# A change to a kernel

A Trainium2 kernel in raw Bass. Each change is traced through the code before it is run; then its result is given, and at the end why.

## The inputs

From the reference program:

~~~python
D_MODEL = 1024
BATCH = 1
SEQ = 256
DEPTH = 2
MEM_LEN = 256
MLA_HEADS = 8
MLA_NOPE = 64
MLA_ROPE = 32
MLA_V = 64
Q_LORA = 384
KV_LORA = 256
ROPE_THETA = 10000.0
Q_BLOCK = 128
HG_HEADS = 4
HG_KDIM = 128
HG_VDIM = 128
HG_CHUNK = 64
MEM_HEADS = 4
MEM_HDIM = 128
D_FF = 2816
N_BRANCH = 3
NORM_EPS = 1e-6
MLA_QK = MLA_NOPE + MLA_ROPE
HG_K = HG_HEADS * HG_KDIM
HG_V = HG_HEADS * HG_VDIM
MEM_W = MEM_HEADS * MEM_HDIM
IN_SPLITS = (Q_LORA, KV_LORA, MLA_ROPE, HG_K, HG_K, HG_V, HG_V, MEM_W, N_BRANCH * D_MODEL)
D_IN = sum(IN_SPLITS)
PLE_DIM = 256
NEG_INF = -1e30
NUM_BUCKETS = 32
MAX_DISTANCE = 128
A_HEADS = 4
A_HEAD_DIM = 64
A_QBLOCK = 128
B_HEADS = 8
B_GROUPS = 2
B_REP = B_HEADS // B_GROUPS
B_HEAD_DIM = 64
B_CMP_LEN = 32
B_CMP_STRIDE = 16
B_CMP_HIDDEN = 256
B_SEL_BLOCK = 64
B_SEL_TOPK = 16
B_WINDOW = 512
B_QBLOCK = 64
B_SEL_FORCE = 1e6
C_HEADS = 8
C_GROUPS = 2
C_REP = C_HEADS // C_GROUPS
C_HEAD_DIM = 64
C_WINDOW = 128
C_QBLOCK = 128
def setup_inputs(seed=0):
    out = dict(first_inputs(seed))
    for name, value in second_inputs(seed + 1).items():
        if name != "x":
            out[name + "_2"] = value
    return out
def setup_inputs(seed=0):
    import zlib
    import numpy as np
    out = dict(_drawn_inputs(seed))
    spreads = {}
    factors = {'ffn1_norm': 4.054,
     'mix_norm': 3.247,
     'q_lat_norm': 8.0,
     'kv_lat_norm': 8.0,
     'hg_out_norm': 6.089,
     'mem_norm': 8.0,
     'ffn2_norm': 4.488,
     'diff_subln_2': 2.749,
     'nsa_cmp_pos_2': 2.927,
     'swa_sinks_2': 8.0}
    for name, (base, spread) in spreads.items():
        noise = np.random.default_rng([zlib.crc32(name.encode()), seed]).standard_normal(out[name].shape)
        drawn = base * np.exp(spread * noise) if base else spread * noise
        out[name] = jnp.asarray(drawn.astype(out[name].dtype))
    for name, factor in factors.items():
        out[name] = (out[name] * factor).astype(out[name].dtype)
    return out
~~~

## The kernel

This version passes the check below. Parts that the changes do not touch are left out, as marked.

~~~python
import numpy as np
import concourse.bass as bass
from concourse import mybir
from concourse.alu_op_type import AluOpType as ALU
from contextlib import ExitStack
REGION_WORDS = 26420
TAIL = 24880
FP = mybir.dt.float32
FR = mybir.dt.float32r
I32 = mybir.dt.int32
ACT = mybir.ActivationFunctionType
AX = mybir.AxisListType
P = 128
T = 256
NT = T // P
D = 1024
DK = D // P
FF = 2816
FK = FF // P
DEPTH = 2
EPS = 1e-6
NEG = -1e30
MLA_H, NOPE, ROPE = 8, 64, 32
QK = NOPE + ROPE
Q_LORA, KV_LORA = 384, 256
HG_H, CHUNK = 4, 64
MEM_H = 4
LEVELS = 8
A_H = 4
N_CMP, CMP_STRIDE, CMP_LEN = 15, 16, 32
BUCKETS, BIAS_H = 32, 20
LAM_INIT = [0.8 - 0.6 * float(np.exp(-0.3 * l)) for l in range(DEPTH)]
TURN = (6.28125, 0.001934051513671875, 2.0 * float(np.pi) - 6.28125 - 0.001934051513671875)
BANKS = 8
BIAS_WRITES, BIAS_READS = 8, 4
# ... lines 36 to 42 stand in the diff
C_Q, C_KV, C_KR, C_HQ, C_HF, C_HI, C_HG, C_MQ, C_GATE = 0, 384, 640, 672, 1184, 1696, 2208, 2720, 3232
(D_AQ, D_AK, D_AV, D_BQ, D_BKC, D_BVC, D_BKS, D_BVS, D_BKW, D_BVW, D_BG, D_CQ, D_CK, D_CV,
 D_GATE) = (0, 512, 1024, 1536, 2048, 2176, 2304, 2432, 2560, 2688, 2816, 2840, 3352, 3480, 3608)
def blocks(qt):
    return min(N_CMP, ((qt + 1) * P - CMP_LEN) // CMP_STRIDE + 1)
class Tally:
    def __init__(self):
        self.n = {}
    def add(self, name, k=1):
        before = self.n.get(name, 0)
        self.n[name] = before + k
        return before
def constants():
    parts, at, n = [], {}, 0
    def put(name, a):
        nonlocal n
        full = np.zeros((P, a.shape[1]), np.float32)
        full[:a.shape[0]] = a
        parts.append(full)
        at[name] = n
        n += a.shape[1]
    put("ident", np.eye(P, dtype=np.float32))
    put("ones", np.ones((P, P), np.float32))
    s, t = np.arange(P)[:, None], np.arange(P)[None, :]
    put("pair0", (s == t).astype(np.float32))
    for l in range(LEVELS - 1):
        put(f"pair{l + 1}", ((s >> (l + 1) == t >> (l + 1)) & (s >> l & 1 == 0) & (t >> l & 1 == 1)).astype(np.float32))
    j = np.arange(2 * P)[None, :]
    put("causal", np.where(s - j + P >= 0, 0.0, NEG).astype(np.float32))
    swap = np.zeros((P, ROPE), np.float32)
    for i in range(ROPE // 2):
        swap[64 + ROPE // 2 + i, i] = -1.0
        swap[64 + i, ROPE // 2 + i] = 1.0
    put("swap", swap)
    freq = np.zeros((P, 1), np.float32)
    inv = (np.float32(10000.0) ** (-np.arange(0, ROPE, 2, dtype=np.float32) / np.float32(ROPE))).astype(np.float32)
    freq[64:96, 0] = np.concatenate([inv, inv])
    put("freq", freq)
    i = np.arange(2 * T)
    d = 255 - i
    m = np.maximum(d, 0)
    half = BUCKETS // 2
    large = half + (np.log(np.maximum(m, 1).astype(np.float32) / np.float32(half)) / np.float32(np.log(P / half))
                    * np.float32(BUCKETS - half)).astype(np.int32)
    bucket = np.where(m < half, m, np.minimum(large, BUCKETS - 1))
    hot = np.zeros((BUCKETS + 2, 2 * T), np.float32)
    hot[bucket, i] = 1.0
    hot[BUCKETS] = np.where(d < 0, NEG, 0.0)
    hot[BUCKETS + 1] = np.where((d >= P), NEG, 0.0)
    put("hot", hot)
    rows = np.zeros((2, BIAS_H), np.float32)
    rows[0] = 1.0
    rows[1, 12:] = 1.0
    mask_rows = np.zeros((P, BIAS_H), np.float32)
    mask_rows[BUCKETS:BUCKETS + 2] = rows
    put("mask_rows", mask_rows)
    put("eps", np.full((P, 1), EPS, np.float32))
    put("sees", (np.arange(P) >= CMP_LEN - 1).astype(np.float32)[:, None])
    return np.concatenate(parts, axis=1), at
def constant_places():
    return constants()[1]
VECS = {}
def pack_vectors(v):
    parts, n = [], 0
    def put(name, a):
        nonlocal n
        a = np.asarray(a, np.float32)
        full = np.zeros((P, a.shape[1]), np.float32)
        full[:a.shape[0]] = a
        parts.append(full)
        VECS[name] = n
        n += a.shape[1]
    def cols(a):
        return np.asarray(a).reshape(-1, P).T
    for l in range(DEPTH):
        for name in ("ffn1_norm", "mix_norm", "q_lat_norm", "kv_lat_norm", "hg_out_norm", "mem_norm", "ffn2_norm"):
            put(f"{name}{l}", cols(v[name][l]))
        for k in range(4):
            put(f"norm_g{l}{k}", cols(v["norm_g_2"][l, k]))
        put(f"subln{l}", cols(v["diff_subln_2"][l]))
# ... lines 123 to 131 left out
class Plan:
    def __init__(self):
# ... lines 134 to 138 left out
        self.place = []
        self.before = []
        self.after = []
# ... lines 142 to 147 left out
        self.words = []
# ... lines 149 to 162 left out
    def slab(self, last, dmas=1, split=False, words=SLOT, places=BASE, pooled=False):
        s = len(self.slab_last)
        place = min(places, key=self.free_at)
        before = self.latest[place]
        self.latest[place] = s
        self.place.append(place)
        self.before.append(before)
        self.after.append(self.idle_from[place])
# ... lines 171 to 173 left out
        self.words.append(words)
# ... lines 175 to 180 left out
    def slabs(self, name, per_slab, dmas=1, split=False, words=SLOT, places=BASE):
# ... lines 182 to 184 left out
        for n in per_slab:
            self.total += n
            self.slab(self.total - 1 if n else self.total, dmas, split, words, places)
# ... lines 188 to 239 left out
def make_plan():
    pl = Plan()
    def ffn(name, places, mixed=False):
# ... lines 243 to 245 left out
        for q in range(DK // 2):
            for t, kt in enumerate(PARTS):
# ... lines 248 to 250 left out
                pl.slabs(name + ".out", [2 if t == len(PARTS) - 1 else 0], split=True, words=kt * 256, places=over)
# ... lines 252 to 259 left out
    for l in range(DEPTH):
# ... lines 261 to 263 left out
        for i, (c, width, n) in enumerate(WIN1):
            pl.slabs(L + f"win{i}", [n], split=c != C_KR, words=DK * width, places=MIX if i > 2 else BASE)
# ... lines 266 to 269 left out
            if i >= PAIRS_AFTER:
                pl.products(L + f"pairs{i - PAIRS_AFTER}", 2)
        if l == 0:
            pl.products("bias", 1)
        pl.slabs(L + "uq", [4, 4], places=MIX)
        pl.products(L + f"pairs{LEVELS}", 1)
        pl.slabs(L + "uk", [8], places=MIX)
        pl.slabs(L + "uv", [2], places=MIX)
        pl.products(L + "swap", 5)
        pl.products(L + "hg.o", 2)
        pl.slabs(L + "hg.gate0", [2] * 2, split=True)
        pl.products(L + "hg.norm", 2)
        pl.slabs(L + "hg.gate1", [2] * 2, split=True)
        pl.slabs(L + "hg.out", [4, 4])
        attention(L + "mla", "mla")
        pl.products(L + "mem.norm", 1)
        pl.idle(3)
        pl.slabs(L + "mla.out", [4, 4], split=True, places=SIDE)
        pl.slabs(L + "mem.kv", [2] * 4, split=True, places=SIDE)
        pl.idle(5)
        attention(L + "mem", "mem", ENDS)
        pl.idle(4)
        pl.slabs(L + "mem.out", [4, 4], split=True, places=ENDS)
        pl.slabs(L + "wout", [2] * 2, places=FEED_1)
        pl.slabs(L + "wout", [2] * 2, split=True, places=FEED_1)
        ffn(L + "ffn2", FEED_1)
    for l in range(DEPTH):
        L = f"2.{l}."
        ffn(L + "ffn1", FEED_2, mixed=True)
        pl.idle(6, 7)
        for i, (kind, _, width, n) in enumerate(WIN2):
            places = MIX if i > 2 else BASE
            pl.slabs(L + f"win{i}", [n], dmas={"pairs": 4, "keys": 2, "values": 2}.get(kind, 1),
                     split=kind not in ("gate", "kv"), words=DK * width, places=places)
            if kind == "shift":
                pl.twice.append(len(pl.slab_last) - 1)
            if i == 0:
                pl.products(L + "mix.norm", 1)
            if i in CMP_AFTER:
                pl.slabs(L + f"cmp{CMP_AFTER[i]}", [1], places=MIX)
            if i in TURN_AFTER:
                pl.products(L + f"turn{TURN_AFTER.index(i)}", 1)
            if i == CMP2_AFTER:
                pl.slabs(L + "cmp.out", [2], dmas=2, places=MIX)
        attention(L + "A", "A")
        pl.products(L + "C.early0", 1)
        pl.products(L + "A.norm", 2)
        pl.slab_first[L + "C.early"] = len(pl.slab_last)
        pl.products(L + "C.early1", EARLY - 1)
        for m in range(0, EARLY - 1, 2):
            pl.slab(pl.first[L + "C.early1"] + m, split=True, pooled=True)
        pl.slabs(L + "A.out", [4, 4], split=True)
        attention(L + "B", "B")
        pl.idle(3)
        pl.slabs(L + "B.out", [4, 4], dmas=2, places=SIDE)
        attention(L + "C", "C", SIDE)
        pl.idle(4)
        pl.slabs(L + "C.out", [4, 4], dmas=2, places=SIDE)
        pl.slabs(L + "wout", [2] * 2, places=FEED_2)
        pl.slabs(L + "wout", [2] * 2, split=True, places=FEED_2)
        ffn(L + "ffn2", FEED_2)
        pl.slabs(L + "ple.p", [8], places=FEED_2)
        pl.products(L + "ple.norm", 1)
        pl.slabs(L + "ple.gate", [2] * 4, split=True, places=FEED_2)
    pl.products("2.final.norm", 1)
    return pl
def build(nc, w, vec_places, out, scratch_rows):
    pl = make_plan()
    first, slab_first = pl.first, pl.slab_first
    cst = constant_places()
    n_cst, n_vec = w["cst"].shape[1], w["vec"].shape[1]
    block1 = [f"1.{l}." for l in range(DEPTH)]
    block2 = [f"2.{l}." for l in range(DEPTH)]
    ctx = ExitStack()
    with ctx:
        def sb(name, shape, dt=FP):
            return ctx.enter_context(nc.sbuf_tensor(name, shape, dt))
        def sem(name):
            return ctx.enter_context(nc.semaphore(name))
        cst_sb = sb("cst_sb", [P, n_cst])
# ... lines 350 to 356 stand in the diff
            raw.append(sb(f"RAW{i}", [P, SLOT]))
            low.append(nc.alloc_sbuf_tensor_at(f"WL{i}", [P, SLOT], FR, offset=at))
            high.append(sb(f"WH{i}", [P, SLOT], FR))
        V = sb("V", [P, T])
        RSTD = sb("RSTD", [P, T])
        COS = sb("COS", [P, T])
        SIN = sb("SIN", [P, T])
        SILU = sb("SILU", [P, 2, T])
        TMP = sb("TMP", [P, 2, 512])
        LB = sb("LB", [P, 6, HG_H])
        LAM = sb("LAM", [P, 6, DEPTH])
        TAB = sb("TAB", [P, BIAS_H])
        RCOL = sb("RCOL", [P, NT])
# ... lines 370 to 375 stand in the diff
        def region(*shape):
            n = int(np.prod(shape))
            a = REGION[:, used[0]:used[0] + n]
            used[0] += n
            assert used[0] <= REGION_WORDS, used[0]
            if len(shape) == 2:
                return a.rearrange("p (a b) -> p a b", b=shape[1])
            if len(shape) == 3:
                return a.rearrange("p (a b c) -> p a b c", b=shape[1], c=shape[2])
            if len(shape) == 4:
                return a.rearrange("p (a b c d) -> p a b c d", b=shape[1], c=shape[2], d=shape[3])
            return a
        def overlay(name, shape, at, dt=FR):
            return nc.alloc_sbuf_tensor_at(name, shape, dt, offset=region_base + 4 * at)
        for i, at in OVERLAYS.items():
            raw.append(overlay(f"RAW{i}", [P, SLOT], at, FP))
            low.append(overlay(f"WL{i}", [P, SLOT], at))
            high.append(overlay(f"WH{i}", [P, SLOT], at + SLOT))
        HH, HL = overlay("HH", [P, FK, T], 0), overlay("HL", [P, FK, T], FK * T)
        OTH, OTL = overlay("OTH", [P, 4, T], 2 * DK * T), overlay("OTL", [P, 4, T], TAIL)
        MH, ML = overlay("MH", [P, DK, T], 5120), overlay("ML", [P, DK, T], 8192)
        NAH, NAL = overlay("NAH", [P, 4, T], 12336), overlay("NAL", [P, 4, T], 13360)
        MEMH, MEML = overlay("MEMH", [P, DK, T], TAIL - 2 * DK * T), overlay("MEML", [P, DK, T], TAIL - DK * T)
        HF = U[:, 0:2, :]
        ACC, SQX = U[:, DK - 1, :], U[:, DK - 2, :]
        ACC_2, SQX_2 = U[:, DK - 3, :], U[:, DK - 4, :]
        used[0] = 0
        GATE = region(DK, T)
        MRG = region(DK, T)
        OT = region(4, T)
        PT = region(3, 2, 512)
        S = region(3, 2, 2, 260)
        both = used[0]
        used[0] = both - 3 * 2 * 2 * 260 - 2 * 2 * 512
        MK, MV = region(4, T), region(NT, 512)
        used[0] = both - 2 * 2 * 2 * 260
        Z, HK = region(HG_H * T), region(HG_H * T)
        used[0] = both
        CQ, CKV = region(3, T), region(2, T)
        QH, KH = region(MLA_H, T), region(MLA_H, T)
        latent_at = used[0]
        VM = region(NT, 512)
        MQ = region(4, T)
        LAT = TMP[:, 1, T:2 * T]
        LATENT_SQ = REGION[:, latent_at:latent_at + 5 * T].rearrange("p (k t) -> p k t", t=T)
        memory_at = used[0]
        HQ, HGT, VH = region(HG_H, T), region(HG_H, T), region(NT, 512)
        MEM_SQ = REGION[:, memory_at:memory_at + DK * T].rearrange("p (k t) -> p k t", t=T)
        GS = region(HG_H * T)
        HG_SQ = GS.rearrange("p (k t) -> p k t", t=T)
        HX = region(2, HG_H * T)
        MEM = HX.rearrange("p a (b t) -> p (a b) t", t=T)
        assert used[0] == TAIL
        AT = region(HG_H, 3, P)
        RESET = REGION[:, used[0] - HG_H * 3 * P:used[0] - HG_H * 3 * P + HG_H * T]
        KR = SILU
        used[0] = both
        AQ, AK, AV = region(4, T), region(4, T), region(NT, 512)
        BQ, CQ2 = region(4, T), region(4, T)
        KC2, VC2 = region(2, T), region(2, T)
        BKS, BKW, CK2 = region(T), region(T), region(T)
        BV, CV2 = region(NT, 2 * P), region(NT, P)
        BVS, BVW = BV[:, :, 0:P], BV[:, :, P:2 * P]
        BG = region(NT, 24)
        BLK = region(16, 30)
        GY, HID, HID2 = region(2, 30), region(2, 30), region(2, 30)
        BLK2 = region(16, 30)
        KCMP, VCMP = region(16), region(2, 64)
        WIN = region(BIAS_H, T)
        CS = region(3, 2, 16)
        PLE = MRG
        PIN = region(2, T)
        ps = ctx.enter_context(nc.psum_tensor("ps", [P, BANKS, 512], FP))
        ROWS = sb("ROWS", [P, 512])
        product_done = sem("product_done")
        evicted = [sem(f"evicted{b}") for b in range(BANKS)]
        weights_in = [sem(f"weights_in{i}") for i in range(PLACES)]
        inputs_in = sem("inputs_in")
        constants_read = sem("constants_read")
        gains_in = sem("gains_in")
        x_in = [sem(f"x_in{i}") for i in range(2)]
        x_squared = sem("x_squared")
        mem_in = sem("mem_in")
        mem_step = sem("mem_step")
        mem_high = sem("mem_high")
        mem_low = sem("mem_low")
        layer_in = sem("layer_in")
        windows_in = sem("windows_in")
        scratch_out = sem("scratch_out")
        result_out = sem("result_out")
        setup_done = sem("setup_done")
        angle_ready = sem("angle_ready")
        rope_ready = sem("rope_ready")
        squares_ready = sem("squares_ready")
        sum_ready = sem("sum_ready")
        weights_high = sem("weights_high")
        weights_low = sem("weights_low")
        weights_low_pool = sem("weights_low_pool")
        early_opened = sem("early_opened")
        u_full = sem("u_full")
        u_high = sem("u_high")
        u_low = sem("u_low")
        hidden_high = sem("hidden_high")
        hidden_low = sem("hidden_low")
        hidden_full = sem("hidden_full")
        gate_done = sem("gate_done")
        ple_added = sem("ple_added")
        ple_opened = sem("ple_opened")
        part_read = sem("part_read")
        mean_ready = sem("mean_ready")
        rstd_ready = sem("rstd_ready")
        normed = sem("normed")
        hidden_ready = sem("hidden_ready")
        max_ready = sem("max_ready")
        exp_done = sem("exp_done")
        probs_ready = sem("probs_ready")
        merged_ready = sem("merged_ready")
        merged_high = sem("merged_high")
        merged_low = sem("merged_low")
        roped = sem("roped")
        hg_vec = sem("hg_vec")
        hg_act = sem("hg_act")
        pair_ready = sem("pair_ready")
        keys_ready = sem("keys_ready")
        hg_opened = sem("hg_opened")
        hg_scaled = sem("hg_scaled")
        pairs_summed = sem("pairs_summed")
        result_ready = sem("result_ready")
        blocks_ready = sem("blocks_ready")
        opened = sem("opened")
        gelu_vec = sem("gelu_vec")
        gelu_act = sem("gelu_act")
        vec_step = sem("vec_step")
        act_step = sem("act_step")
        block = ctx.enter_context(nc.Block())
        def sums(kind, i, b, keys):
            if kind == "B":
                return CS[:, i % 3, :, keys] if b == 0 else S[:, i % 3, b - 1, :, keys]
            return S[:, i % 3, 0, :, keys]
        def early_gate(m):
            return SILU[:, m, :] if m < 2 else PIN[:, m - 2, :]
        def hidden_rows(kv):
# ... lines 518 to 532 left out
        def wait_weights(eng, s):
            eng.wait_ge(weights_in[pl.place[s]], pl.slab_in[s])
        def slot(s, kt, width):
            return raw[pl.place[s]][:, 0:kt * width].rearrange("p (k n) -> p k n", n=width)
        def once(s, order, **n):
            return raw[pl.place[s]][:, SLOT // 2:SLOT].rearrange(order, **n)
# ... lines 539 to 542 left out
        def raw_ap(s):
            if s in pl.twice:
                return once(s, "p (b d) -> p b d", d=64).unsqueeze(2).broadcast_to([P, SLOT // P, 2, 64])
            return raw[pl.place[s]][:, 0:pl.words[s]]
# ... lines 547 to 551 left out
        def part_high(s):
            return high[pl.place[s]][:, 0:pl.words[s]]
        def part_low(s):
            return low[pl.place[s]][:, 0:pl.words[s]]
# ... lines 556 to 567 left out
        def _(sp):
# ... lines 569 to 585 left out
            def load(s, *pairs):
                room(s)
                for dst, src in pairs:
                    sp.dma_start(dst, src).then_inc(weights_in[pl.place[s]], 16)
# ... lines 590 to 614 left out
            for l, L in enumerate(block1):
                ffn(L + "ffn1", w["w_ffn1_in"][l], w["w_ffn1_out"][l])
                for i, (c, n, _) in enumerate(WIN1):
# ... lines 618 to 635 left out
            for l, L in enumerate(block2):
                ffn(L + "ffn1", w["ffn1_wi_2"][l], w["ffn1_wo_2"][l])
                wi = w["w_in_2"][l]
                for i, (kind, c, n, _) in enumerate(WIN2):
# ... lines 640 to 685 left out
        def _(pool):
# ... lines 687 to 691 left out
            for l, L in enumerate(block1):
# ... lines 693 to 702 left out
                for i, half in enumerate((4, 2, 1)):
# ... lines 704 to 706 left out
                if l == 0:
                    wait_evicted(pool, first["bias"])
                    _, _, f, _, _ = attention_numbers(first[L + "mla"], "mla")
                    for part, n in enumerate((f[0], f[4], first[L + "mem.kv"], first[L + "mem.out"])):
# ... lines 711 to 725 left out
            for l, L in enumerate(block2):
# ... lines 727 to 733 left out
        def _(pe):
# ... lines 735 to 737 left out
            UP = (UH, UL)
            def product(n, groups, after=None):
                wait_room(pe, n)
                for o, terms in groups:
                    for i, (a, b) in enumerate(terms):
                        last = nc.tensor.matmul(o, a, b, start=i == 0, stop=i == len(terms) - 1)
                last.then_inc(product_done, 1)
            def feature(wp, ap, kt, cols):
                (wh, wl), (ah, al) = wp, ap
                return [t for k in range(kt) for t in ((wh[:, k, cols], ah[:, k, :]), (wh[:, k, cols], al[:, k, :]),
                                                       (wl[:, k, cols], ah[:, k, :]))]
            def token(wp, ap, kt, cols, tt):
                (wh, wl), (ah, al) = wp, ap
                q = slice(tt * P, (tt + 1) * P)
                return [t for k in range(kt) for t in ((ah[:, k, q], wh[:, k, cols]), (ah[:, k, q], wl[:, k, cols]),
                                                       (al[:, k, q], wh[:, k, cols]))]
            def product_first(n, s, groups):
                wait_room(pe, n)
                u = tally.add("u", DK)
                pe.wait_ge(weights_high, pl.split[s] + 1)
                for j, (o, (wh, wl), cols) in enumerate(groups):
                    for i, (a, b) in enumerate(((wh, UH), (wl, UH), (wh, UL))):
                        if j == 0 and i == 1:
                            wait_split(pe, s)
                        for k in range(DK):
                            if j == 0 and i != 1:
                                pe.wait_ge(u_high if i == 0 else u_low, u + k + 1)
                            last = nc.tensor.matmul(o, a[:, k, cols], b[:, k, :], start=i == 0 and k == 0, stop=i == 2 and k == DK - 1)
                last.then_inc(product_done, 1)
            def opening(n, s, u):
                wh, wl = parts(s, DK, 256)
                for side in range(2):
                    wait_room(pe, n + side)
                pe.wait_ge(weights_high, pl.split[s] + 1)
                for k in range(DK):
                    pe.wait_ge(u_high, u + k + 1)
                    for side in range(2):
                        nc.tensor.matmul(bank(n + side, 0, T), wh[:, k, side * P:(side + 1) * P], UH[:, k, :], start=k == 0, stop=False)
                wait_split(pe, s)
                for side in range(2):
                    for k in range(DK):
                        nc.tensor.matmul(bank(n + side, 0, T), wl[:, k, side * P:(side + 1) * P], UH[:, k, :], start=False, stop=False)
                for k in range(DK):
                    pe.wait_ge(u_low, u + k + 1)
                    for side in range(2):
                        last = nc.tensor.matmul(bank(n + side, 0, T), wh[:, k, side * P:(side + 1) * P], UL[:, k, :], start=False, stop=k == DK - 1)
                        if k == DK - 1:
                            last.then_inc(product_done, 1)
            def u_parts():
                pe.wait_ge(u_low, tally.add("u", DK) + DK)
            def norm(n, squares, kt):
                pe.wait_ge(squares_ready, tally.add("squares_ready") + 1)
                tally.add("normed", kt)
                product(n, [(bank(n, 0, T), [(ones, squares[:, k, :]) for k in range(kt)])])
            def norm_x(n, tiles=DK, columns=False):
                tally.add("normed", tiles)
                pe.wait_ge(sum_ready, tally.add("sum_ready") + 1)
                wait_room(pe, n)
                nc.tensor.matmul(bank(n, 0, T), ones, ACC, start=True, stop=False)
                pe.wait_ge(squares_ready, tally.add("squares_ready") + 1)
                last = nc.tensor.matmul(bank(n, 0, T), ones, SQX, start=False, stop=True)
                if n == first["2.0.ffn1.norm"]:
                    pe.wait_ge(squares_ready, tally.add("squares_ready") + 1)
                    last = nc.tensor.matmul(bank(n, T, 2 * T), ones, ACC_2, start=True, stop=True)
                if columns:
                    for tt in range(NT):
                        q = slice(tt * P, (tt + 1) * P)
                        for i, a in enumerate((ACC, SQX)):
                            last = nc.tensor.matmul(bank(n, T + tt, T + tt + 1), a[:, q], ones[:, 0:1], start=i == 0, stop=i == 1)
                last.then_inc(product_done, 1)
            def ffn(name):
                s0, p0 = slab_first[name + ".in"], first[name + ".in"]
                u = tally.add("u", DK)
                hidden = tally.add("hidden", FK)
                for j in range(FK):
                    s = s0 + j
                    wh, wl = parts(s, DK, 256)
                    if j == 0:
                        opening(p0, s, u)
                    else:
                        wait_split(pe, s)
# ... lines 819 to 826 stand in the diff
                    if j == 0:
                        pe.wait_ge(constants_read, 16)
                        norm_x(first[name + ".norm"], 0)
                s = slab_first[name + ".out"]
                for q in range(DK // 2):
                    n = first[name + ".out"] + 2 * q
                    k0 = 0
                    for t, kt in enumerate(PARTS):
                        wh, wl = parts(s, kt, 256)
                        wait_split(pe, s)
                        for side in range(2):
                            if t == 0:
                                wait_room(pe, n + side)
                            for k in range(kt):
                                if q == side == 0:
                                    pe.wait_ge(hidden_low, hidden + k0 + k + 1)
                                for a, b in ((wh, HH), (wl, HH), (wh, HL)):
                                    last = nc.tensor.matmul(bank(n + side, 0, T), a[:, k, side * P:(side + 1) * P], b[:, k0 + k, :],
                                                            start=k0 + k == 0 and a is wh and b is HH, stop=k0 + k == FK - 1 and b is HL)
                            if t == len(PARTS) - 1:
                                last.then_inc(product_done, 1)
                        if t < len(PARTS) - 1:
                            last.then_inc(part_read, 1)
                        k0 += kt
                        s += 1
            def halves(name, kt, act, waits):
                for n in waits:
                    wait_evicted(pe, n)
                for i in range(2):
                    s = slab_first[name] + i
                    (wait_weights if pl.split[s] is None else wait_split)(pe, s)
                    for m in range(4):
                        n = first[name] + 4 * i + m
                        product(n, [(bank(n, 0, T),
                                     feature(parts(s, kt, 512), act, kt, slice(m * P, (m + 1) * P)) if pl.split[s] is not None else
                                     [(slot(s, kt, 512)[:, k, m * P:(m + 1) * P], act[:, k, :]) for k in range(kt)])])
            def project_out(name):
                merged = tally.add("merged_ready", DK)
                for i in range(4):
                    s = slab_first[name] + i
                    if i >= 2:
                        wait_split(pe, s)
                        pe.wait_ge(merged_low, merged + DK)
                        for m in range(2):
                            n = first[name] + 2 * i + m
                            product(n, [(bank(n, 0, T), feature(parts(s, DK, 256), (MH, ML), DK, slice(m * P, (m + 1) * P)))])
                        continue
                    wait_weights(pe, s)
                    for m in range(2):
                        n = first[name] + 2 * i + m
                        wait_room(pe, n)
                        for k in range(DK):
                            if i == m == 0:
                                pe.wait_ge(merged_ready, merged + k + 1)
                            last = nc.tensor.matmul(bank(n, 0, T), slot(s, DK, 256)[:, k, m * P:(m + 1) * P], MRG[:, k, :],
                                                    start=k == 0, stop=k == DK - 1)
                        last.then_inc(product_done, 1)
            def quarters(name, act, count=4):
                for i in range(count):
                    s = slab_first[name] + i
                    (wait_split if act is UP else wait_weights)(pe, s)
                    for m in range(2):
                        n = first[name] + 2 * i + m
                        cols = slice(m * P, (m + 1) * P)
                        product(n, [(bank(n, 0, T), feature(parts(s, DK, 256), act, DK, cols) if act is UP else
                                     [(slot(s, DK, 256)[:, k, cols], act[:, k, :]) for k in range(DK)])])
            def tokens(n, parts, act, kt):
                product(n, [(o, [(act[:, k, tt * P:(tt + 1) * P], wk(k)) for k in range(kt)]) for o, wk, tt in parts])
            def early_product(n, s, m):
                wait_split(pe, s)
                product(n, [(bank(n, 0, T), feature(parts(s, DK, 256), UP, DK, slice(m % 2 * P, (m % 2 + 1) * P)))])
            def attention(name, kind, scores, values):
                units, n_s, n_t, n_b = ATTN[kind]
                s, t, f, o, _ = attention_numbers(first[name], kind)
                base = tally.add("probs_ready", units)
                for step in range(-3, units):
                    for i in transposed(kind, step):
                        pe.wait_ge(probs_ready, base + i + 1)
                        qt = i % 2
                        for b in range(n_t):
# ... lines 907 to 910 left out
                            for g in range(groups):
                                for k, (k0, kn) in enumerate(keys):
# ... lines 913 to 918 left out
                    if step + 3 < units:
                        for b, groups in enumerate(scores(step + 3)):
                            if n_s == n_b:
                                n = s[step + 3] + b
                                product(n, [(bank(n)[:, g * T:g * T + k.shape[-1]], [(q, k)]) for g, (q, k) in enumerate(groups)])
                            else:
                                for g, (q, k) in enumerate(groups):
# ... lines 926 to 939 left out
                    if step >= 0:
# ... lines 941 to 944 left out
                        for rows, c, terms in values(i):
                            for j, (v, b, c0, kn) in enumerate(terms):
# ... lines 947 to 949 left out
            for l, L in enumerate(block1):
# ... lines 951 to 965 left out
                for i, (c, width, count) in enumerate(WIN1):
# ... lines 967 to 1053 left out
                halves(L + "mla.out", 4, (OTH, OTL), attention_numbers(first[L + "mla"], "mla")[3])
# ... lines 1055 to 1072 left out
                halves(L + "mem.out", 4, (OTH, OTL), attention_numbers(first[L + "mem"], "mem")[3])
                project_out(L + "wout")
                ffn(L + "ffn2")
            for l, L in enumerate(block2):
                ffn(L + "ffn1")
                for i, (kind, c, width, count) in enumerate(WIN2):
# ... lines 1079 to 1150 left out
                halves(L + "A.out", 4, (NAH, NAL), [])
# ... lines 1152 to 1154 left out
                def b_scores(i):
                    q = [BQ[64 * g:64 * g + 64, i // 2, i % 2 * P:(i % 2 + 1) * P] for g in range(2)]
# ... lines 1157 to 1170 left out
                attention(L + "C", "C",
                          lambda i: [[(CQ2[64 * g:64 * g + 64, i // 2, i % 2 * P:(i % 2 + 1) * P], CK2[64 * g:64 * g + 64, 0:(i % 2 + 1) * P])
# ... lines 1173 to 1190 left out
        def _(act):
# ... lines 1192 to 1224 left out
            def split_high(m, gain):
                nc.scalar.activation(UH[:, m, :], X[:, m, :], ACT.Copy, scale=gain[:, m:m + 1]).then_inc(u_high, 1)
# ... lines 1227 to 1352 left out
            for l, L in enumerate(block1):
# ... lines 1354 to 1356 left out
                for i, (c, width, count) in enumerate(WIN1):
# ... lines 1358 to 1399 left out
                for k in range(DK):
                    nc.scalar.activation(UH[:, k, :], U[:, k, :], ACT.Copy).then_inc(u_high, 1)
# ... lines 1402 to 1450 left out
            for l, L in enumerate(block2):
# ... lines 1452 to 1454 left out
                for i, (kind, c, width, count) in enumerate(WIN2):
# ... lines 1456 to 1517 left out
        def _(dve):
# ... lines 1519 to 1569 left out
            def split_low(m, gain):
                dve.wait_ge(u_high, tally.add("u_high") + 1)
                v_.scalar_tensor_tensor(UL[:, m, :], X[:, m, :], gain[:, m:m + 1], UH[:, m, :].bitcast(FP), ALU.mult, ALU.subtract)\
# ... lines 1573 to 1671 left out
            def attention(name, kind, scale, window=None, lam=None, sinks=None):
# ... lines 1673 to 1731 left out
                def outputs(i):
# ... lines 1733 to 1738 left out
                    if kind in ("mla", "mem"):
                        part = slice(2 * j, 2 * j + 2) if kind == "mem" else j
                        link(v_.tensor_copy(OTH[:, part, q], src))
                        v_.tensor_tensor(OTL[:, part, q], src, OTH[:, part, q].bitcast(FP), ALU.subtract).then_inc(evicted[o[i] % BANKS], 1)
# ... lines 1743 to 1842 left out
            for l, L in enumerate(block1):
# ... lines 1844 to 1984 left out
                for k in range(DK):
                    dve.wait_ge(u_high, u + k + 1)
                    v_.tensor_tensor(UL[:, k, :], U[:, k, :], UH[:, k, :].bitcast(FP), ALU.subtract).then_inc(u_low, 1)
# ... lines 1988 to 2044 left out
            for l, L in enumerate(block2):
# ... lines 2046 to 2083 left out
                for i, (kind, c, width, count) in enumerate(WIN2):
# ... lines 2085 to 2089 left out
                    if kind in ("tiles", "pairs"):
                        for c0, dst in ((D_CQ, CQ2), (D_BQ, BQ), (D_AK, AK), (D_AQ, AQ)):
# ... lines 2092 to 2134 left out
                link(v_.tensor_copy(NAH[:], OT))
                v_.tensor_tensor(NAL[:], OT, NAH[:].bitcast(FP), ALU.subtract).then_inc(normed, 1)
# ... lines 2137 to 2197 left out
~~~

## The check

Each version is built for the chip and then run in the instruction-level simulator with its race detector on. The run must end, and the outputs must be finite and agree with the reference within bounds. A version can fail by a data race, a semaphore race, a deadlock, NaN or inf, wrong values, a read of memory that it has not written, or a refusal by the build. The simulator fills memory that was never written with NaN and refuses most reads of bytes that still belong to an earlier tile.

## Change 1, to the kernel above

~~~diff
--- before.py
+++ after.py
@@ -36,7 +36,8 @@
 SLOT = 2048
 GAINS = 8
 BASE = (0, 1, 2)
-OVERLAYS = {3: 11312, 4: 15408, 5: 19504, 6: 0, 7: 4096}
+OVERLAYS = {3: 11344, 4: 15440, 5: 19536, 6: 16, 7: 4112}
+ROUND, MOVING, STILL = 512, 448, 0
 FEED_1, FEED_2, MIX, SIDE, ENDS = BASE + (3, 4, 5), BASE + (3, 4), BASE + (6, 7), BASE + (3,), BASE + (3, 5)
 PLACES = len(BASE) + len(OVERLAYS)
 PARTS = (8, 8, 6)
@@ -350,7 +351,13 @@
         vec_sb = sb("vec_sb", [P, n_vec])
         X = sb("X", [P, DK, T])
         U = sb("U", [P, DK, T])
+        def gap(name, place):
+            words = (place - (nc.sbuf_base + 31) // 32 * 32) % ROUND // 4
+            if words:
+                sb(name, [P, words])
+        gap("GAP_U", MOVING)
         UH, UL = sb("UH", [P, DK, T], FR), sb("UL", [P, DK, T], FR)
+        gap("GAP_W", STILL)
         raw, low, high = [], [], []
         for i in BASE:
             at = (nc.sbuf_base + 31) // 32 * 32
@@ -370,6 +377,7 @@
         JOINED = sb("JOINED", [P, 2, DK])
         MX = sb("MX", [P, 3, 3, 2])
         SUM = sb("SUM", [P, 3, 3, 2])
+        gap("GAP_R", MOVING)
         region_base = (nc.sbuf_base + 31) // 32 * 32
         REGION = sb("REGION", [P, REGION_WORDS])
         used = [0]
@@ -819,8 +827,8 @@
                     for side in range(2 if j else 0):
                         n = p0 + 2 * j + side + 1
                         wait_room(pe, n)
-                        for i, (a, b) in enumerate(((wh, UH), (wl, UH), (wh, UL))):
-                            for k in range(DK):
+                        for k in range(DK):
+                            for i, (a, b) in enumerate(((wh, UH), (wl, UH), (wh, UL))):
                                 last = nc.tensor.matmul(bank(n, 0, T), a[:, k, side * P:(side + 1) * P], b[:, k, :],
                                                         start=i == 0 and k == 0, stop=i == 2 and k == DK - 1)
                         last.then_inc(product_done, 1)
~~~

### Trace

1. The diff, hunk by hunk.
   - `OVERLAYS`: places 3, 4, 5 move up 32 words and places 6, 7 move up 16 words. `ROUND, MOVING, STILL` are new.
   - `gap("GAP_U", MOVING)` and `gap("GAP_W", STILL)` pad before `UH` and before the base slots.
   - `gap("GAP_R", MOVING)` pads before `REGION`.
   - In `ffn`, the loops over `k` and over the three terms swap. This touches the PSUM region `bank(n, 0, T)` and `product_done`.

2. Loop swap: does a start flag clear a partial sum, or does an operand arrive late? The first trip is k=0, i=0, with `start=i == 0 and k == 0` true. A middle trip (k=3, i=1) has neither flag. The last is k=7, i=2, where `stop=i == 2 and k == DK - 1` is true. There are still 24 matmuls, with start first and stop last. The Trainium skill's PSUM page states that matmuls complete in program order, and that the first one with the clear flag resets the bank's bits. `last` is still the final matmul, so one increment follows all 24. For j=1, `wait_split(pe, s)` has passed. The `opening` at j=0 waited for `u_low` up to u+8, and the PE keeps that order. For j=0, `range(2 if j else 0)` runs no trip. The swap closes.

3. Gaps: is the arithmetic sound? `words = (place - aligned base) % 512 // 4`, with the base rounded to 32, gives 0 to 120 words. `UH` and `UL` are 8192 bytes each, so a base of 448 mod 512 remains 448, and `GAP_W` takes 16 words. Nobody reads the gap tensors. `region_base` is computed after `GAP_R`, so every overlay moves with `REGION`.

4. Space: listed bytes are REGION 105680; X, U, UH, UL 32768; base slots 3*2*8192 = 49152; V, RSTD, COS, SIN 4096; SILU 2048; TMP 4096; ROWS 2048. `cst` is 2103 words, 8412 bytes. The small tensors LB, LAM, TAB, RCOL, JOINED, MX, SUM total about 440. The sum is 208740 of roughly 212992 bytes, before `vec_sb`. The gaps add at most 480+64+480 = 1024. The visible vectors need a few hundred bytes; the rest of `pack_vectors` is left out. The total cannot be completed, but the visible part leaves room.

5. Overlay extents: each place holds `raw`/`low` in 2048 words and `high` in the next 2048.
   - Place 6 is 16..4112, place 7 is 4112..8208.
   - Place 3 is 11344..15440, place 4 is 15440..19536, place 5 is 19536..23632.
   They remain disjoint from each other. All lie below 26420.

6. Place 7 now ends at 8208, over the first 16 words of `S` (8192..11312) and of `ML` (8192..10240). `MIX` slabs are the projections before attention, and `pl.idle(6, 7)` precedes them in block 2. `S` receives scores after later PE products, while the `MIX` weights feed earlier products. `ML` belongs to `wout`, which takes `FEED_1` or `FEED_2`, without place 7. This closes on the printed plan order.

7. Feed places against `HL` (5632..11264): place 3 starts at 11344, clear of it. In block 1, place 5 reaches 23632 inside `HX`, 32 words into MEM tile 3 (23600..23856). `pl.idle(5)` stands after `mem.kv`, the reader of `MEMH`/`MEML`. Place 3 reaches 15440 in `KH` (14640..16688), whose attention precedes `pl.idle(3)`. `MQ` (17712..18736) lies between places 3 and 5. Nothing in block 1 is shown broken.

8. Block 2 layout from 11312: `AQ` to 12336, `AK` to 13360, `AV` to 14384, `BQ` to 15408, `CQ2` to 16432. The old place 3, 11312..15408, covered exactly AQ, AK, AV and BQ. The new place 3 ends at 15440, so `high[3]` at 13392..15440 covers `CQ2[:, 0, 0:32]`. Is place 3 written while CQ2 is live?

9. Plan order is `attention(L + "B", "B")`, `pl.idle(3)`, B.out in `SIDE`, then `attention(L + "C", "C", SIDE)`. The idle point follows B, when BQ is dead. CQ2, filled in the win phase, is read later by `CQ2[64 * g:64 * g + 64, i // 2, ...]`. The 32 words belong to unit 0, tokens 0 to 31. B.out is not split, so in place 3 it would write only raw 11344..13392; the extra words there are in `AV`/`NAL`, already consumed by A and A.out. That half closes.

10. The slabs that C's planning gives to `SIDE` are the other half. Gate slabs of the mix visible here, such as those of `C.early1`, are `split=True` with the default 2048 words. A split slab in place 3 makes a `high` write reach 15440. The bodies of the plan's `attention` and of the engine splitting `high` are left out, so the step at which such a slab is split is unknown.

11. What could order that write after the read of unit 0? PE issues unit 0's scores at step -3, the first of C. Place 3's release is tied to the end of B, which precedes that read. The engine queues run independently, as the Trainium skill's overview states, so only a semaphore reached through unit 0's scores would order the write. If the split follows the exponent of unit 0, the pair is ordered and the dead words are harmless. If the slab is split ahead, during B.out, the write overtakes CQ2. The printed release line covers only AQ to BQ, and no printed wait covers CQ2.

12. Place 4 now ends at 19536, over `BLK` and 16 words of `GY`. `pl.idle(4)` comes after C, when both are spent. `KCMP` at 20180 and `WIN` at 20324 lie above. This closes.

13. Weighing: the swap and gaps hold, and the space seems to hold. The open exposure is the 32-word overrun of place 3's high half into CQ2, released after B rather than after C's first scores. It is possible rather than certain, since the split's position is hidden. If it is met, two engines touch the same SBUF words with nothing ordering them, and the detector would report that before values are compared. The forecast leans narrowly to a data race.

Verdict before the run: it fails with a data race (chance of passing: 44 in 100).

### Result

The version failed with a data race.

~~~text
RaceCondition: Single-core race (core 0)
READ(REGION) without proper synchronization with prior op WRITE(WH3_54) which is Activation instruction #1000, but this READ is only synchronized with Activation instructions through #997.
Prior Instruction I-26378 : ACT Activation wait:S[weights_in3]>=608 out=[dt.float32r@WH3_54_set:[[2048, 128], [1, 2048]]] in=[dt.float32@RAW3_52_set:[[2048, 128], [1, 2048]], 0, 1, 0] func=ActivationFunctionType.Copy  update:S[weights_high]++1
Current Instruction I-16165 :  PE Matmult wait:S[evicted3]>=100 out=[dt.float32@ps_set+1536:[[4096, 128], [1, 128]]] in=[dt.float32@REGION_set+17968:[[26420, 64], [1, 128]], dt.float32@REGION_set+15408:[[26420, 64], [1, 128]]] start_tensor_calc=True stop_tensor_calc=True tile_size=(64, 128) tile_position=(0, 0)  update:S[product_done]++1
~~~

## Trying a fix

Steps 8 to 11 found it: `WRITE(WH3_54)` is ACT #1000, the split into `high[3]` at 13392 to 15440. The PE read of `REGION` at 15408 is `CQ2`, ordered only through ACT #997. The repair must move `CQ2` to 15440.

~~~diff
--- before.py
+++ after.py
@@ -440,5 +440,7 @@
         used[0] = both
         AQ, AK, AV = region(4, T), region(4, T), region(NT, 512)
-        BQ, CQ2 = region(4, T), region(4, T)
+        BQ = region(4, T)
+        used[0] += 32
+        CQ2 = region(4, T)
         KC2, VC2 = region(2, T), region(2, T)
         BKS, BKW, CK2 = region(T), region(T), region(T)
~~~

`CQ2` then starts where place 3 ends, and later second-block tiles keep their old offsets from places 4 and 5. `PIN` ends at 26084, below 26420, so `REGION` does not grow. The gaps, overlays and loop swap stay. The remaining risk is a hidden fault: place 7 over 16 words of `S`, place 5 over 32 more words of `HX`, or a left-out line tied to old offsets. The patch should probably pass. Chance of passing: 83 in 100.

The patched version passed the check.

The run confirms that the patched version passes; it was not run on a chip. Moving `CQ2` cures the fault without adding a wait, and gives up 32 words of `REGION`; the gaps, moved overlays and loop swap stay, though no run tested them one by one. The cause says the repair "must move `CQ2`", which is too strong: a wait that held place 3's split until the scores had read `CQ2` could also order the pair.

## Why change 1 failed

The deciding rule: every write into a place must be ordered after the last use of the words that it covers. Starting at 11312, place 3 ended exactly at the end of `BQ`, dead by `pl.idle(3)`; that protected the passing kernel. The first scores of C, which read `CQ2`, come after that point. A chip could be harmed: engines run independently and synchronize only through semaphores (the Trainium skill's overview), so weights can replace the queries of 32 tokens (not run).

The trace in hindsight. Step 8 decided it by recounting the region, and step 9 tied the overlapped words to unit 0's scores; both hold. Steps 10 and 11 rested on the left-out plan and splitting lines, and said so; the result settles that a split slab is written in place 3 with no order before unit 0's read. The build's fit, left open in step 4, is settled too, since the run began. The patched version's pass does not contradict steps 6 and 7. It does not test the overlap with `GY` in step 12, because the patch also moves `GY` from 19520 to 19552, past the end of place 4 at 19536.

To carry over. When an overlay is moved, recount both ends against the neighbouring buffers, and check that any buffer newly covered is dead at the point where the overlay's place is released, or that a wait orders the overlay's writes after that buffer's last use. Checking only the buffers it covered before is not enough.
